# A change to a kernel

A Trainium2 kernel in Tile. Each change is traced through the code before it is run; then its result is given, and at the end why.

## The inputs

From the reference program:

~~~python
D_MODEL = 2048
BATCH = 1
SEQ = 512
DEPTH = 1
CHUNK = 64
MEM_TOKENS = 256
NORM_EPS = 1e-6
GDN_HEAD_DIM = 128
GDN_WIDTH = D_MODEL // 2
GDN_HEADS = GDN_WIDTH // GDN_HEAD_DIM
GDN_CONV = 4
GDN_COLS = 4 * GDN_WIDTH + 2 * GDN_HEADS
RWKV_HEAD_DIM = 64
RWKV_WIDTH = D_MODEL - GDN_WIDTH
RWKV_HEADS = RWKV_WIDTH // RWKV_HEAD_DIM
RWKV_DECAY_RANK = 64
RWKV_AAA_RANK = 64
RWKV_GATE_RANK = 160
RWKV_GN_EPS = 64e-5
RWKV_COLS = 3 * RWKV_WIDTH + RWKV_DECAY_RANK + RWKV_AAA_RANK + RWKV_GATE_RANK
IN_PROJ_COLS = GDN_COLS + RWKV_COLS
XA_HEADS = 4
XA_HEAD_DIM = D_MODEL // XA_HEADS
D_FF = 4 * D_MODEL
kernel_name = "hybrid_gdn_rwkv7_xattn_block"
~~~

The reference program's inputs, by name, type and shape:

~~~text
x: float32 [1, 512, 2048]
mem: float32 [1, 256, 2048]
norm_mix: float32 [1, 2048]
w_in: float32 [1, 2048, 7472]
gdn_conv_w: float32 [1, 4, 3072]
gdn_A_log: float32 [1, 8]
gdn_dt_bias: float32 [1, 8]
gdn_norm_w: float32 [1, 128]
rwkv_mu: float32 [1, 3360]
rwkv_w0: float32 [1, 1024]
rwkv_w2: float32 [1, 64, 1024]
rwkv_a0: float32 [1, 1024]
rwkv_a2: float32 [1, 64, 1024]
rwkv_g2: float32 [1, 160, 1024]
rwkv_k_k: float32 [1, 1024]
rwkv_k_a: float32 [1, 1024]
rwkv_r_k: float32 [1, 16, 64]
rwkv_ln_w: float32 [1, 1024]
rwkv_ln_b: float32 [1, 1024]
w_out: float32 [1, 2048, 2048]
norm_xattn: float32 [1, 2048]
norm_mem: float32 [1, 2048]
xattn_wq: float32 [1, 2048, 2048]
xattn_wk: float32 [1, 2048, 2048]
xattn_wv: float32 [1, 2048, 2048]
xattn_wo: float32 [1, 2048, 2048]
norm_mlp: float32 [1, 2048]
mlp_w_up: float32 [1, 2048, 8192]
mlp_w_down: float32 [1, 8192, 2048]
norm_final: float32 [2048]
~~~

## The kernel

This version passes the check below. Parts that the changes do not touch are left out, as marked.

~~~python
import math
from contextlib import ExitStack
import numpy as np
import concourse.bass as bass
import concourse.tile as tile
from concourse import mybir
F32 = mybir.dt.float32
F32R = mybir.dt.float32r
AF = mybir.ActivationFunctionType
ALU = mybir.AluOpType
AX = mybir.AxisListType
PSUM = bass.MemoryType.PSUM
DRAM = bass.MemoryType.DRAM
P = 128
# ... lines 15 to 22 left out
for _n, _w in (("ident", 128), ("ones", 128), ("mA", 128),
               ("lv64", 2 * 64), ("cen", 64), ("sneg", 128), ("mbias", 128),
# ... lines 25 to 37 left out
def constants():
# ... lines 39 to 43 left out
    put("ident", np.eye(P))
# ... lines 45 to 54 left out
    put("cen", np.tile(np.eye(64) - 1.0 / 64, (2, 1)))
# ... lines 56 to 59 left out
def build(tc, I, out):
    nc = tc.nc
    V, S, GP, PE = nc.vector, nc.scalar, nc.gpsimd, nc.tensor
# ... lines 63 to 68 left out
    pq_cm = tc.tile_pool(name="pq", bufs=1)
    pq = pq_cm.__enter__()
# ... lines 71 to 74 left out
    cst = pq.tile([P, NCST - NC0], F32, name="cst")
# ... lines 76 to 84 left out
    ident, ones = K("ident"), K("ones")
# ... lines 86 to 93 left out
    def psb(nm, tag="mx", bufs=2):
        return tile_of(ps, [P, 512], F32, tag, nm, bufs)
    def mm(o, l, r, start=True, stop=True):
        PE.matmul(o, l, r, start=start, stop=stop)
# ... lines 98 to 100 left out
    def split(src, hi, lo, gain=None):
        if gain is None:
            S.copy(hi, src)
# ... lines 104 to 117 left out
    def wload(src):
        raw = wraw()
        nc.sync.dma_start(raw if len(src.shape) == 2 else raw.rearrange("p (a b) -> p a b", b=P), src)
# ... lines 121 to 123 left out
    def gemm(pt, wsrc, nk, hi, lo):
        for h in range(nk // 8):
            wh, wl = wload(wsrc[:, h * 1024:(h + 1) * 1024] if nk > 8 else wsrc)
            for kk in range(8):
                k = h * 8 + kk
                sl = slice(kk * P, (kk + 1) * P)
# ... lines 130 to 134 left out
    state = {"table": "", "dma": 0.0, "shape": None}
    CROSS = 150.0
    def tile_of(pool, shape, dt, tag, nm, bufs):
        t = pool.tile(shape, dt, tag=tag, name=nm, bufs=bufs)
# ... lines 139 to 157 left out
    DV, AC, GS, TE, SY = (Lane(e, k) for e, k in ((V, "DVE"), (S, "ACT"), (GP, "POOL"), (PE, "PE"), (nc.sync, "SP")))
    def cost(op):
        eng, nm, _, a, k, out, ins, _ = op
        n = out.free_size()
        if eng == "PE":
            l = ins[0]
            if l.dtype == F32R:
                return n * 0.417 + (13.3 if state["shape"] is None else 120.0)
            sh = (l.partition_size(), l.free_size())
            sw = 0 if state["shape"] == sh or sh == (128, 128) else 100
            if nm == "transpose":
                return sw + (110 if sh[0] > 64 else 40)
            if sh == (64, 64):
# ... lines 171 to 176 stand in the diff
                return 60 + 0.3 * n
            if nm == "tensor_scalar":
                return 210 + 0.45 * n
            if nm == "tensor_tensor_scan":
                return 90 + 2.2 * n
            return 190 + 1.05 * n if nm == "scalar_tensor_tensor" else 154 + 1.05 * n
        if eng == "ACT":
            need = {AF.Tanh: "e", AF.Ln: "l", AF.Exp: "e"}.get(a[2] if len(a) > 2 else None)
            return (140 + 0.885 * n + 80 * sum(isinstance(x, bass.AP) for x in k.values())
                    + (40 if len(a) > 2 else 0) + (1283 if need and need != state["table"] else 0))
        if eng == "POOL":
# ... lines 188 to 198 left out
    def issue(op):
# ... lines 200 to 203 left out
        if eng == "SP":
            clock[eng] = t + (620 if any(x.tensor.name[:2] in ("bg", "nd") for x in [out] + ins) else 330)
            size = math.prod(out.shape) * 4
            state["dma"] = max(state["dma"], t + 330) + size / 300
            t, eng = max(state["dma"] + 700, t + 2900) + slack[1], "DMA"
# ... lines 209 to 211 left out
        if eng == "PE":
            state["shape"] = None if ins[0].dtype == F32R else (ins[0].partition_size(), ins[0].free_size())
        if eng == "ACT" and len(a) > 2 and a[2] in (AF.Tanh, AF.Ln, AF.Exp):
            state["table"] = "l" if a[2] == AF.Ln else "e"
# ... lines 216 to 260 left out
        yield AC.activation(o, x, AF.Ln, bias=eps, scale=scale)
# ... lines 262 to 265 left out
    def split_(src, hi, lo, gain=None):
        if gain is None:
            yield AC.copy(hi, src)
# ... lines 269 to 274 left out
    def sums_(pt, which, sq):
        yield lambda: not lock
        lock.append(pt)
        hi, lo = (tile_of(pm, [P, 512], F32R, t, f"{t}_{pt.tensor.name}", 1) for t in ("sumh", "suml"))
        yield from split_(sq, hi, lo)
        yield TE.matmul(pt, which, lo, start=True, stop=False)
        yield TE.matmul(pt, which, hi, start=False, stop=True)
# ... lines 282 to 291 left out
    def tl(tag, w=512, bufs=1, shape=None):
        cnt[0] += 1
        return tile_of(pm, shape or [P, w], F32, tag, f"{tag}_{cnt[0]}", bufs)
# ... lines 295 to 314 left out
    def rawload(i):
# ... lines 316 to 318 left out
        o = raws[i] if len(wq[i][1].shape) == 2 else raws[i].rearrange("p (a b) -> p a b", b=M)
        return SY.dma_start(o, wq[i][1])
    def loader():
        w = nm = 0
        for i, (kind, _) in enumerate(wq):
            yield lambda: i in raws
            if kind == "w":
                if w in (2, 3):
                    hi, lo = (tile_of(pm, [P, 1024], F32R, t, f"w{t}", 1) for t in ("BK", "AR", "GA", "GB")[2 * w - 4:2 * w - 2])
# ... lines 328 to 366 left out
    def xload(k):
        xr[k] = tl(("gq", "gk", "gv", "gz", "gkn", "gqn", "gEs", "gEG", "gqd", "gAq", "gkt", "tA", "E2", "k", "kp", "Kt")[k])
# ... lines 369 to 377 left out
    def xsum():
# ... lines 379 to 388 left out
        pt = psb("pss", "scr", 1)
        yield TE.matmul(pt, ones, acc, start=True, stop=True)
        yield from rsq_(rstd, pt, 1.0 / 2048, b_eps6)
    dp = pq.tile([P, 28], F32, name="dp")
    omu, nA = dp[:, 0:27], dp[:, 27:28]
    hw0, ha0, hka, hgnw, hconv = (cols(n) for n in ("w0", "a0", "ka", "gnw", "conv"))
    onesr = pq.tile([P, P], F32R, name="onesr")
    bonesr = pq.tile([P, P], F32R, name="bonesr")
    def derived():
        yield DV.tensor_scalar(out=omu, in0=cols("mu"), scalar1=-1.0, scalar2=1.0, op0=ALU.mult, op1=ALU.add)
        for t in (hw0, ha0, hka, hgnw, hconv):
            yield DV.tensor_scalar(out=t, in0=t, scalar1=0.5, scalar2=None, op0=ALU.mult)
        yield after("consts")
        yield DV.tensor_copy(onesr, ones)
# ... lines 403 to 408 stand in the diff
    def evict(n, pt):
        yield after("rstd")
        yield lambda: bool(yfree)
        b = yfree.pop(0)
        yield DV.tensor_tensor(out=ybuf[b][:, 3:515], in0=pt, in1=rstd, op=ALU.mult)
        ys[n] = b
        events.add(("py", n))
    def gemm_(pts, his, los, first, nk=KD, left=None):
        w = len(pts)
        for h in range(nk // 8):
            for j in range(w):
                yield half(first + h * w + j)
            for kk in range(8):
                k = h * 8 + kk
                sl = slice(kk * P, (kk + 1) * P)
# ... lines 424 to 426 left out
                for j, pt in enumerate(pts):
                    wh, wl = halves[first + h * w + j]
                    yield TE.matmul(pt, wh[:, sl], his[k], start=(k == 0), stop=False)
                    yield TE.matmul(pt, wh[:, sl], los[k], start=False, stop=False)
                    yield TE.matmul(pt, wl[:, sl], his[k], start=False, stop=(k == nk - 1))
# ... lines 432 to 436 left out
    def projections():
# ... lines 438 to 441 left out
        for n in range(2, NIN):
            if n == NSQ[3] + 3:
# ... lines 444 to 446 left out
                yield TE.matmul(pt[:, 0:M], ones, mc[:, 0:M], start=True, stop=False)
                yield TE.matmul(pt[:, 0:M], ones, mc[:, M:2 * M], start=False, stop=True)
# ... lines 449 to 456 left out
        for i, (n, h) in enumerate(kpo):
# ... lines 458 to 463 left out
            for k in range(8 * h, 8 * h + 8):
                yield lambda: len(mhl) > k
                sl = slice(k % 8 * P, k % 8 * P + P)
                ab = [TE.matmul(pt, wh[:, sl], mhl[k], start=k == 0, stop=k == KD - 1),
                      TE.matmul(pt[:, 0:M], wl[:, sl], mhl[k][:, 0:M], start=False, stop=False)]
# ... lines 469 to 475 left out
        for i in range(2 * KD):
# ... lines 477 to 480 left out
            pts = [psb(f"kq{n}_{g}_{hh}", ("mm", "mg")[hh], 2) for hh in range(2)]
            for hh, pt in enumerate(pts):
                for d in range(4):
                    k = g * 8 + hh * 4 + d
                    sl = slice((hh * 4 + d) * P, (hh * 4 + d + 1) * P)
                    ab = [TE.matmul(pt, wh[:, sl], khl[k], start=d == 0, stop=d == 3),
                          TE.matmul(pt[:, 0:M], wl[:, sl], khl[k][:, 0:M], start=False, stop=False)]
# ... lines 488 to 490 left out
    def kevict(n, pt, hi, lo):
# ... lines 492 to 496 left out
        yield AC.copy(u, pt[:, M:2 * M])
        yield DV.tensor_tensor(out=t, in0=pt[:, 0:M], in1=u, op=ALU.add)
        yield DV.tensor_tensor(out=t, in0=t, in1=mw, op=ALU.mult)
# ... lines 500 to 504 left out
    def qevict(i, pts):
        yield lambda: bool(yfree)
        b = yfree.pop(0)
        for hh, pt in enumerate(pts):
            o = ybuf[b][:, hh * M:(hh + 1) * M]
            yield AC.copy(o, pt[:, 0:M])
# ... lines 511 to 518 left out
        yield DV.scalar_tensor_tensor(out=o, in0=y[:, 3:515], scalar=omu[:, mi:mi + 1],
                                      in1=o, op0=ALU.mult, op1=ALU.add)
        yfree.append(ys.pop(n))
    wa = pq.tile([P, T], F32, name="wa")
    sgh, sgl, sst = (pq.tile([P, T], F32R, name=n) for n in ("sgh", "sgl", "sst"))
    RT = pq.tile([P, 4, 3, 8], F32, name="RT")
    Rd = pd.tile([64, T], F32, name="Rd", tag="Rd")
    def rows():
# ... lines 527 to 529 left out
        g8 = slice(32, 40)
        b8 = slice(64, 72)
        yield after("rstd")
        yield AC.activation(nA, col("alog"), AF.Exp)
        yield DV.tensor_scalar(out=nA, in0=nA, scalar1=-1.0, scalar2=None, op0=ALU.mult)
# ... lines 535 to 542 left out
        yield AC.activation(sg1, sg1, AF.Tanh, scale=0.5)
        yield DV.tensor_scalar(out=sg1, in0=sg1, scalar1=0.5, scalar2=0.5, op0=ALU.mult, op1=ALU.add)
# ... lines 545 to 549 left out
        yield DV.tensor_scalar(out=y2[0:32, :], in0=y2[0:32, :], scalar1=0.5, scalar2=0.5,
                               op0=ALU.mult, op1=ALU.add)
        yield AC.copy(sst[0:32, :], y2[0:32, :])
        yield AC.copy(sst[64:96, :], y2[0:32, :])
        yield DV.tensor_tensor(out=y2[0:32, :], in0=y2[0:32, :], in1=sst[0:32, :].bitcast(F32), op=ALU.subtract)
        yield AC.copy(sst[32:64, :], y2[0:32, :])
        x_, e_ = short(t="st"), tl("gkn")
        yield DV.tensor_scalar(out=x_[g8, :], in0=y2[g8, :], scalar1=col("dtb")[g8, :], scalar2=None, op0=ALU.add)
        yield DV.scalar_tensor_tensor(out=e_[g8, :], in0=x_[g8, :], scalar=-1.0, in1=x_[g8, :],
                                      op0=ALU.mult, op1=ALU.min)
        yield AC.activation(e_[g8, :], e_[g8, :], AF.Exp)
        yield AC.activation(e_[g8, :], e_[g8, :], AF.Ln, bias=b_one[g8, :])
        yield DV.scalar_tensor_tensor(out=x_[g8, :], in0=x_[g8, :], scalar=0.0, in1=e_[g8, :],
                                      op0=ALU.max, op1=ALU.add)
        yield DV.tensor_scalar(out=x_[g8, :], in0=x_[g8, :], scalar1=nA[g8, :], scalar2=None, op0=ALU.mult)
        yield DV.tensor_tensor_scan(out=R[g8, :], data0=rs128[g8, :], data1=x_[g8, :], initial=0.0,
                                    op0=ALU.mult, op1=ALU.add)
# ... lines 567 to 569 left out
        yield DV.tensor_tensor(out=t3[g8], in0=R3[g8, :, P - 1:P].broadcast_to([8, 4, P]),
                               in1=R3[g8], op=ALU.subtract)
        yield AC.activation(R[96:104, :], tail[g8, :], AF.Exp)
        yield DV.tensor_scalar(out=R[b8, :], in0=R[b8, :], scalar1=0.5, scalar2=0.5, op0=ALU.mult, op1=ALU.add)
        pt = psb("prt", "scg", 1)
        for c in range(4):
            yield TE.transpose(pt[:, c * P:(c + 1) * P], R[:, c * P:(c + 1) * P], ident)
        yield SY.dma_start(Rd, R[32:96, :])
        yield DV.tensor_copy(RT, pt.rearrange("p (c a b) -> p c a b", a=4, b=32)[:, :, 1:4, 0:8])
    hA, hB = HALF = slice(0, 64), slice(64, 128)
    solving = []
    TAU = [0] * 4 + [1] * 4
    def pairs(*lists):
# ... lines 583 to 590 stand in the diff
        for y in ybuf:
            yield GS.memset(y[:, 0:3], 0.0)
# ... lines 593 to 600 stand in the diff
            for r0 in range(0, zr.shape[0], P):
                m = min(P, zr.shape[0] - r0)
                yield SY.dma_start(zr[r0:r0 + m], zb[0:m, 0:zr.shape[1]])
    def views(z):
        full = z.rearrange("(g s) -> g s", s=4160)[:, 0:4096].rearrange("g (r c) -> r g c", c=64)
        blk = z.rearrange("(q u) -> q u", u=1040)[:, 0:1024].rearrange("q (r c) -> q r c", c=64)[:, :, 0:16]
        return full, blk
    def inverse_blocks(nm, store, m, tags, temps, ready, out, moved=False):
        np_ = 4 * m
        nd = pd.tile([m * 4160], F32, name=f"nd{nm}", tag=f"nd{nm}")
        full, blk = views(nd)
# ... lines 612 to 617 left out
        yield GS.memset(s1[0:np_, 256:512], 0.0)
        yield GS.memset(s1[0:np_, 256:512:17], 1.0)
        yield SY.dma_start(D, blk)
        for j in range(15):
            w = 15 - j
            t = s2[0:np_, 0:w * (j + 1)].rearrange("p (a b) -> p a b", b=j + 1)
            yield GS.tensor_tensor(out=t, in0=D[:, j, j + 1:16].unsqueeze(2).broadcast_to([np_, w, j + 1]),
                                   in1=Td[:, j:j + 1, 0:j + 1].broadcast_to([np_, w, j + 1]), op=ALU.mult)
            yield GS.tensor_tensor(out=Td[:, j + 1:16, 0:j + 1], in0=Td[:, j + 1:16, 0:j + 1], in1=t, op=ALU.add)
        Ud = D
        yield GS.tensor_copy(Ud, Td.rearrange("p a b -> p b a"))
        solving.pop()
        yield ready
        Tm, Tt = (tl(t)[:, 0:m * 32].rearrange("p (c t) -> p c t", t=64) for t in tags[1:])
        for t, b in (("T", Td), ("U", Ud)):
            yield SY.dma_start(views(bg[m, t])[1], b)
        for t, dst in (("T", Tm), ("U", Tt)):
            full = views(bg[m, t])[0]
            n = m // 2
            for z in (0, 1):
                if t == "T" or not moved:
                    yield SM.dma_start(dst[HALF[z]], full[:, z * n:z * n + n, :])
                else:
                    for c in (0, n // 2):
                        yield SM.dma_start(dst[HALF[z ^ (c > 0)], c:c + n // 2, :],
                                           full[:, z * n + c:z * n + c + n // 2, :])
        out += [Tm, Tt]
    def inverse_levels(nm, Tm, Tt, N3, tags, big):
# ... lines 646 to 648 left out
        def prod(a, b, out, l, r):
            return TE.matmul(out[HALF[b]], l[HALF[a]], r[HALF[a]], start=True, stop=True)
        for l in range(2):
            mk = K("lv64")[:, l * 64:(l + 1) * 64].unsqueeze(1).broadcast_to([P, 2, 64])
            xt = tl(tags[0])
            X = v(xt)
            px = [psb(f"{nm}x{l}", "mg"), psb(f"{nm}w{l}", "mg")]
            pr = lambda c, r: prod(r, r ^ c // 2, col64(px[c // 2], c % 2), N3[:, c, r * 64:r * 64 + 64], Tm[:, c, :])
            yield from pairs([pr(*x) for x in L], [pr(*x) for x in H])
# ... lines 658 to 660 left out
            tx = lambda c, a, b, o, n: prod(a, b, col64(o, n), Tt[:, c, :], X[:, c, :])
            xt_ = lambda c, a, b, o, n: prod(a, b, col64(o, n), X[:, c, :], Tt[:, c, :])
            if l == 0:
                yield from pairs([tx(c, r, r, A, 4 + c) for c, r in L] + [xt_(c, r, r, A, c) for c, r in L + H],
# ... lines 665 to 667 left out
                yield DV.tensor_tensor(out=Tt, in0=Tt, in1=v(A), op=ALU.add)
                for a, b, x in ((hA, hB, 64), (hB, hA, 0)):
                    yield AC.copy(big[b, 2:4, x:x + 64], Tt[a, 2:4])
        yield from pairs([p for c in (0, 1) for p in (tx(c, 0, 0, A, c), xt_(c, 1, 1, A, c))],
                         [p for c in (2, 3) for p in (tx(c, 1, 0, B, c - 2), xt_(c, 0, 1, B, c - 2))])
        for f, pt in ((0, A), (2, B)):
            yield DV.tensor_tensor(out=Tm[hA, f:f + 2], in0=Tm[hA, f:f + 2], in1=v(pt)[hA, 0:2], op=ALU.add)
        for f, pt, x in ((0, A, Tt[hB, 0:2]), (2, B, big[hB, 2:4, 64:128])):
            yield DV.tensor_tensor(out=big[hB, f:f + 2, 64:128], in0=x, in1=v(pt)[hB, 0:2], op=ALU.add)
        ys_ = [prod(0, 1, col64(B, 4 + c), N3[:, c, 64:128], Tm[:, c, :]) for c in range(4)]
        us = [xt_(c, c // 2, 0, (A, B)[c // 2], 2 + c % 2) for c in (0, 2, 1, 3)]
        for p in zip(us, ys_):
            yield from p
        Y = xt[:, 256:512]
        yield DV.tensor_copy(Y[hB], B[hB, 256:512])
        for f, pt, x in ((0, A, Tt[hA, 0:2]), (2, B, big[hA, 2:4, 0:64])):
            yield DV.tensor_tensor(out=big[hA, f:f + 2, 0:64], in0=x, in1=v(pt)[hA, 2:4], op=ALU.add)
        for c in range(4):
            yield TE.matmul(col64(A, 4 + c)[hA], Y[hB, c * 64:(c + 1) * 64], big[hB, c, 64:128], start=True, stop=True)
        yield DV.tensor_copy(big[hA, :, 64:128], v(A[:, 256:512])[hA])
    def rwkv(j):
        base = 3 + 7 * j
        js = slice(j * P, (j + 1) * P)
        lw = tl("lw", P)
        yield SM.dma_start(lw, I["w2a2"][:, js])
        c3 = lambda a: a.rearrange("p (c t) -> p c t", t=64)
# ... lines 694 to 696 left out
        yield [TE.matmul(pW, lw[0:64, :], wa[0:64, :], start=True, stop=True),
               TE.matmul(pA, lw[64:128, :], wa[64:128, :], start=True, stop=True)]
        tw = short()
        yield AC.activation(tw, pW, AF.Tanh, scale=0.5, bias=hw0[:, j:j + 1])
        tA = tl("tA")
        yield AC.activation(tA, pA, AF.Tanh, scale=0.5, bias=ha0[:, j:j + 1])
        yield DV.tensor_scalar(out=tw, in0=tw, scalar1=-0.5 * C, scalar2=-0.5 * C, op0=ALU.mult, op1=ALU.add)
        Lg = short()
        yield DV.tensor_tensor_scan(out=Lg, data0=K("rst64"), data1=tw, initial=0.0, op0=ALU.mult, op1=ALU.add)
        E1 = tl("E1", shape=[P, 8, 65])
        yield DV.memset(E1[:, :, 0:1], 1.0)
        yield AC.activation(E1[:, :, 1:65], c3(Lg), AF.Exp)
        E2 = tl("E2")
        yield AC.activation(E2, Lg, AF.Exp, scale=-1.0)
# ... lines 711 to 713 left out
        yield AC.activation(sq, k_, AF.Square, scale=col("kk", j))
# ... lines 715 to 717 left out
        yield DV.tensor_scalar(out=kp, in0=tA, scalar1=-1.0, scalar2=hka[:, j:j + 1], op0=ALU.add, op1=ALU.mult)
        yield DV.scalar_tensor_tensor(out=kp, in0=kp, scalar=1.0, in1=k_, op0=ALU.add, op1=ALU.mult)
# ... lines 720 to 722 left out
        yield DV.scalar_tensor_tensor(out=kk, in0=k_, scalar=col("kk", j), in1=sq, op0=ALU.mult, op1=ALU.mult)
# ... lines 724 to 727 left out
        if j:
            yield after("po", j - 1)
        lam = tl("lam", 8, 2)
        yield DV.tensor_copy(lam.unsqueeze(2), E1[:, :, 64:65])
        BK = tl("BK", shape=[P, 8, 2, 64])
        kE = short()
        yield DV.scalar_tensor_tensor(out=kE, in0=kk, scalar=0.5, in1=E2, op0=ALU.mult, op1=ALU.mult)
        AR = tl("AR", shape=[P, 8, 2, 64])
        yield DV.scalar_tensor_tensor(out=AR[:, :, 0, :], in0=c3(kk), scalar=-1.0, in1=E1[:, :, 0:64],
                                      op0=ALU.mult, op1=ALU.mult)
        yield DV.tensor_tensor(out=AR[:, :, 1, :], in0=c3(r_), in1=E1[:, :, 1:65], op=ALU.mult)
        for h, a, b in ((hA, 0, 1), (hB, 1, 0)):
            yield DV.scalar_tensor_tensor(out=BK[h, :, a, :], in0=c3(tA)[h], scalar=1.0, in1=c3(kE)[h],
                                          op0=ALU.add, op1=ALU.mult)
            yield DV.tensor_tensor(out=BK[h, :, b, :], in0=c3(kp)[h], in1=c3(E2)[h], op=ALU.mult)
        flat = lambda a: a.rearrange("p a b -> p (a b)")
        G = [tl(f"G{nm}", shape=[P, 8, P]) for nm in "AB"]
        GA, GB = G
        for q in range(2):
            pgs = [psb(f"pg{nm}{j}_{q}") for nm in "AB"]
            for c in range(4):
                for pg, h in zip(pgs[::-1], (hB, hA)):
                    yield TE.matmul(pg[:, c * P:(c + 1) * P], flat(BK[h, q * 4 + c]), flat(AR[h, q * 4 + c]),
                                    start=True, stop=True)
            for pg, g in zip(pgs, G):
                yield DV.tensor_tensor(out=g[:, q * 4:q * 4 + 4, :], in0=pg.rearrange("p (c t) -> p c t", t=P),
                                       in1=K("mA").unsqueeze(1).broadcast_to([P, 4, P]), op=ALU.mult)
        def store(full):
            yield SY.dma_start(full[:, 0:8, :], GA[hA, :, 0:64])
            yield SY.dma_start(full[:, 8:16, :], GB[hB, :, 0:64])
        inv = []
        chain(inverse_blocks(f"ri{j}", store, 16, ("k", "r", "E2"), lambda: (short(), short(240)), lambda: True, inv,
                             True), 1, ("ri", j))
        yield DV.scalar_tensor_tensor(out=kp, in0=r_, scalar=col("rk", j), in1=kp, op0=ALU.mult, op1=ALU.mult)
        pb = psb(f"pb{j}")
        yield from sums_(pb, bonesr, kp)
        if j:
            yield after("end", j - 1)
        bon = tl("bon")
        yield DV.tensor_tensor(out=bon, in0=pb, in1=v_, op=ALU.mult)
        events.add(("bon", j))
        CS = [slice(c * 64, (c + 1) * 64) for c in range(8)]
# ... lines 770 to 783 stand in the diff
        pat = [psb(f"pat{j}"), psb(f"pau{j}", "scr", 1)]
        tr = lambda h, c: prod(h, h ^ TAU[c], pat[TAU[c]][:, CS[c % 4]], AR[:, c, 0, :], ident[:, HALF[h]])
        vs = [prod(h, 1 - h, pv[:, CS[c]], v_[:, CS[c]], K("cen")) for h, c in L4 + H4]
# ... lines 787 to 807 stand in the diff
            yield SL.dma_start(lg[r * 32:r * 32 + 32, P:2 * P], I["g2b"][:, js])
        yield after("ri", j)
        Tt = inv[1]
        Tm = inv[0]
        for l in range(2):
            X = c3(tl("k"))
            mk = K("lv64")[:, l * 64:(l + 1) * 64].unsqueeze(1).broadcast_to([P, 4, 64])
            px = [psb(f"ri{j}x{l}"), psb(f"ri{j}w{l}")]
            pr = lambda h, c: prod(h, h ^ TAU[c], px[TAU[c]][:, CS[c % 4]], G[h][:, c, 0:64], Tm[:, c, :])
            yield from pairs([pr(*x) for x in L4], [pr(*x) for x in H4])
            for f in (0, 1):
                yield DV.tensor_tensor(out=X[:, f * 4:f * 4 + 4], in0=c3(px[f])[:, 0:4], in1=mk, op=ALU.mult)
            p2 = psb(f"ri{j}u{l}")
            up = [prod(h ^ TAU[c], h ^ TAU[c], p2[:, CS[c]], X[:, c, :], Tt[:, c, :]) for h, c in L4 + H4]
            if l == 0:
                p1 = [psb(f"ri{j}s{l}", "scr", 1), psb(f"ri{j}t{l}")]
                pr = lambda h, c: prod(h ^ TAU[c], h, p1[TAU[c]][:, CS[c % 4]], Tt[:, c, :], X[:, c, :])
                yield from pairs([pr(*x) for x in L4] + up, [pr(*x) for x in H4])
                for f in (0, 1):
# ... lines 827 to 851 stand in the diff
        yield AC.copy(lgs[0:96, 0:2 * P], lg[0:96, :])
        yield AC.copy(lgs[96:128, 0:P], lg[96:128, 0:P])
# ... lines 854 to 888 stand in the diff
        pvr = psb(f"pvr{j}", "scr", 1)
        yield from sums_(pvr, bonesr, sq)
        yield from rsq_(sq, pvr, 1.0 / 64, b_gn)
        pg = psb(f"pgt{j}", "scr", 1)
        gh, gl, gs = lgs[:, 0:P], lgs[:, 2 * P:3 * P], lgs[0:96, P:2 * P]
        for n, (l, r) in enumerate(((gh, sgh), (gh, sgl), (gl, sgh), (gs, sst[0:96]))):
            yield TE.matmul(pg, l, r, start=n == 0, stop=n == 3)
        yield DV.tensor_tensor(out=cen, in0=cen, in1=sq, op=ALU.mult)
        yield AC.activation(cen, cen, AF.Identity, scale=col("lnw", j), bias=col("lnb", j))
        yield DV.tensor_tensor(out=cen, in0=cen, in1=bon, op=ALU.add)
        yield DV.tensor_tensor(out=cen, in0=pg, in1=cen, op=ALU.mult)
        events.add(("end", j))
        yield SL.dma_start(mixd[8 + j], cen)
    def gdn(h):
        base = 3 + 7 * h + 3
        gsh = lambda w=512: short(w, "sg")
        c3 = lambda a: a.rearrange("p (c t) -> p c t", t=P)
# ... lines 906 to 919 left out
        def normed(x, bias, tag, nm):
            sq = gsh()
            yield AC.activation(sq, x, AF.Square)
            pn = psb(f"gn{h}_{nm}", "mg")
# ... lines 924 to 931 left out
        yield SL.dma_start(E, Rd[h:h + 1, :].broadcast_to([P, T]))
        yield SL.dma_start(B, Rd[32 + h:33 + h, :].broadcast_to([P, T]))
# ... lines 934 to 937 left out
        yield DV.tensor_copy(eg.unsqueeze(2), c3(EG)[:, :, P - 1:P])
        for c in range(4):
            cs = slice(c * P, (c + 1) * P)
            yield DV.scalar_tensor_tensor(out=E[:, cs], in0=E[:, cs], scalar=RT[:, c, 0, h:h + 1],
# ... lines 942 to 944 left out
        yield GS.tensor_tensor(out=c3(Es), in0=c3(E), in1=K("sneg").unsqueeze(1).broadcast_to([P, 4, P]), op=ALU.mult)
        kn = yield from normed(k_, None, "gkn", 0)
        kb = tl("gk")
        yield DV.tensor_tensor(out=kb, in0=kn, in1=B, op=ALU.mult)
        pkk = psb(f"pkk{h}", "mg")
        for c in range(4):
            cs = slice(c * P, (c + 1) * P)
            yield TE.matmul(pkk[:, cs], kn[:, cs], kb[:, cs], start=True, stop=True)
        NTm = Es
        yield DV.tensor_tensor(out=NTm, in0=pkk, in1=Es, op=ALU.mult)
        def store(full):
            yield SY.dma_start(full[:, 0:4, :], c3(NTm)[hA, :, 0:64])
            yield SY.dma_start(full[:, 4:8, :], c3(NTm)[hB, :, 64:128])
# ... lines 958 to 963 left out
        yield DV.tensor_tensor(out=wd, in0=kb, in1=EG, op=ALU.mult)
        yield DV.tensor_tensor(out=qd, in0=qn, in1=EG, op=ALU.mult)
        pqk = psb(f"pqk{h}", "mg")
        for c in range(4):
            cs = slice(c * P, (c + 1) * P)
            yield TE.matmul(pqk[:, cs], kn[:, cs], qn[:, cs], start=True, stop=True)
        Aq = tl("gAq")
        yield DV.tensor_tensor(out=Aq, in0=pqk, in1=E, op=ALU.mult)
        pkt = psb(f"pkt{h}", "mg")
        for c in range(4):
            cs = slice(c * P, (c + 1) * P)
            yield TE.transpose(pkt[:, cs], kn[:, cs], ident)
        kt = tl("gkt")
        yield DV.tensor_tensor(out=c3(kt), in0=c3(pkt), in1=RT[:, :, 2, h:h + 1].broadcast_to([P, 4, P]), op=ALU.mult)
# ... lines 978 to 980 left out
        for c in range(4):
            cs = slice(c * P, (c + 1) * P)
            yield TE.transpose(pvt[:, cs], v_[:, cs], ident)
        vb = tl("gv")
        yield DV.tensor_tensor(out=c3(vb), in0=c3(pvt), in1=RT[:, :, 1, h:h + 1].broadcast_to([P, 4, P]), op=ALU.mult)
# ... lines 986 to 988 left out
        yield AC.activation(zt, z, AF.Tanh, scale=0.5)
        zs = tl("gz")
        yield DV.scalar_tensor_tensor(out=zs, in0=zt, scalar=1.0, in1=z, op0=ALU.add, op1=ALU.mult)
        yfree.append(ys.pop(base + 3))
        yield after("gi", h)
        Tm, Tt = inv
        N3 = c3(NTm)
        yield from inverse_levels(f"gi{h}", Tm, Tt, N3, ("gkn", "gk", "gqn"), TtG)
        vns, Ss = tl("gE"), tl("gEG")
        for c in range(4):
            cs = slice(c * P, (c + 1) * P)
            r1 = vb[:, cs]
            if c > 0:
                p1 = psb(f"gs1_{h}_{c}", "scg", 1)
                yield TE.matmul(p1[:, 0:P], wd[:, cs], Ss[:, cs], start=True, stop=True)
                r1 = short(P, "sg")
                yield DV.tensor_tensor(out=r1, in0=vb[:, cs], in1=p1[:, 0:P], op=ALU.subtract)
            p2 = psb(f"gs2_{h}_{c}", "scg", 1)
            yield TE.matmul(p2[:, 0:P], TtG[:, c, :], r1, start=True, stop=True)
            yield DV.tensor_copy(vns[:, cs], p2[:, 0:P])
            if c == 3:
                break
            p3 = psb(f"gs3_{h}_{c}", "scg", 1)
            yield TE.matmul(p3[:, 0:P], kt[:, cs], vns[:, cs], start=True, stop=True)
            nx = slice((c + 1) * P, (c + 2) * P)
            if c == 0:
                yield DV.tensor_copy(Ss[:, nx], p3[:, 0:P])
            else:
                yield DV.scalar_tensor_tensor(out=Ss[:, nx], in0=Ss[:, cs], scalar=eg[:, c:c + 1], in1=p3[:, 0:P],
                                              op0=ALU.mult, op1=ALU.add)
        po = psb(f"gpo{h}", "scg", 1)
        for c in range(4):
            cs = slice(c * P, (c + 1) * P)
            yield TE.matmul(po[:, cs], vns[:, cs], Aq[:, cs], start=True, stop=c == 0)
            if c > 0:
                yield TE.matmul(po[:, cs], Ss[:, cs], qd[:, cs], start=False, stop=True)
        o = tl("gkt")
        yield AC.copy(o, po)
# ... lines 1027 to 1031 left out
        yield DV.tensor_tensor(out=o, in0=o, in1=sq, op=ALU.mult)
        yield DV.scalar_tensor_tensor(out=o, in0=o, scalar=hgnw, in1=zs, op0=ALU.mult, op1=ALU.mult)
# ... lines 1034 to 1060 left out
    def memnorm(pt, mw):
# ... lines 1062 to 1064 left out
        yield AC.copy(mrs, mw)
# ... lines 1066 to 1102 left out
    HA, HB = slice(0, M), slice(M, 2 * M)
    comb = [[None] * 8 for _ in range(7)]
    B11, T1, T2, T3, T4, B22, B21 = range(7)
    def put(i, k, src):
        t = comb[i][k]
        S.copy(t[:, HA], src)
# ... lines 1109 to 1125 left out
    def strassen(nm, pool, src, ks, done, used=None, first=False, wide=(), sums=None):
        w = len(ks) * P
        def raw(p_, tag, bufs, i):
            cnt[0] += 1
            r = p_.tile([P, 1024], F32, tag=tag, name=f"{tag}_{cnt[0]}", bufs=bufs)[:, 0:w] \
                if p_ is pw else p_.tile([P, pool[1]], F32, tag=tag, name=f"{tag}_{cnt[0]}", bufs=bufs)[:, 0:w]
# ... lines 1132 to 1134 left out
        def product(i, tag, a):
# ... lines 1136 to 1139 left out
            pt = psb(f"{nm}_{i}", tag)
            pa_ = pt[:, HA]
            last = len(ks) - 1
            for zs in (range(last), range(last, last + 1)) if first else (range(last + 1),):
                for z in zs:
                    k, sl = ks[z], slice(z * P, z * P + P)
# ... lines 1146 to 1159 left out
        def add(o, a, b, op=ALU.add):
# ... lines 1161 to 1172 left out
        p1 = product(B11, "mx", a11)
        c1 = sums[0] if sums else sl2()
        c11, c12 = u1, u4 = c1[:, HA], c1[:, HB]
        S.copy(u1, p1[0])
        for x in p1[1:]:
# ... lines 1178 to 1204 left out
        p3 = product(B22, "mg", s4)
        plus(c12, u4, p3)
# ... lines 1207 to 1218 left out
    def spread(*which):
        for i, k in which:
            comb[i][k] = (btile if k < 3 or i == B21 and k < 6 else act_tile)(f"ob{i}_{k}")
# ... lines 1222 to 1232 left out
    def vmultiply(s):
        kind, n, h = vsteps[s]
        wh, wl = wts.pop(s)
        if kind == "v":
# ... lines 1237 to 1239 left out
            for k in range(h * 8, h * 8 + 8):
                sl = slice(k % 8 * P, k % 8 * P + P)
# ... lines 1242 to 1247 left out
        if h == 0:
            banks[n] = [psb(f"vo{n}_{mt}", ("mg", "mm")[n % 2]) for mt in range(2)]
        for mt in range(2):
            for e in range(2):
                d = h * 2 + e
                sl = slice(e * 512, e * 512 + 512)
# ... lines 1254 to 1258 left out
    def leave(s):
# ... lines 1260 to 1262 left out
        if kind == "v":
# ... lines 1264 to 1268 left out
            S.copy(u, pt[:, M:2 * M])
# ... lines 1270 to 1273 left out
        for mt, pt in enumerate(banks.pop(n)):
            ev = sl2()
            S.copy(ev, pt)
# ... lines 1277 to 1287 left out
    for s in range(64):
        items = [(i, k) for i, k in made_at.get(s, ())]
        for i, k in items:
            comb[i][k] = (btile if k < 3 or i == B21 and k < 6 else act_tile)(f"ob{i}_{k}")
# ... lines 1292 to 1302 left out
        for t, x in srcs:
            S.copy(t[:, HA], x)
# ... lines 1305 to 1364 left out
    prob = [btile(f"pr{m}", F32) for m in range(16)]
# ... lines 1366 to 1368 left out
    def attend(pt, wh, wl, half):
        for kk in range(4 * half, 4 * half + 4):
            sl = slice(kk * P, (kk + 1) * P)
# ... lines 1372 to 1375 left out
    def softmax(t):
        g, pts, probs = turn[0]
        mx, nb, sm = (pl.tile([P, 2], F32, tag=f"{x}1", name=f"{x}{g}_{t}", bufs=4) for x in ("mx", "nb", "sm"))
# ... lines 1379 to 1381 left out
        for e, pr in enumerate(prs):
            S.activation(pr, pts[t][:, e * M:(e + 1) * M], AF.Exp, bias=nb[:, e:e + 1], scale=rcol[:, t:t + 1],
                         accum_out=sm[:, e:e + 1])
        V.reciprocal(out=sm, in_=sm)
        for e, pr in enumerate(prs):
            V.tensor_scalar(out=pr, in0=pr, scalar1=sm[:, e:e + 1], scalar2=None, op0=ALU.mult)
        probs += prs
    def turned():
        g, _, probs = turn.pop(0)
        for e in range(2):
            for mt in range(2):
                pt = psb(f"ptr{g}_{e}_{mt}", "mm", 2)
                for t in range(4):
                    PE.transpose(pt[:, t * P:(t + 1) * P], probs[t * 2 + e][:, mt * P:(mt + 1) * P], ident)
                kk = (g * 2 + e) * 2 + mt
                S.copy(phi[kk], pt)
                V.tensor_tensor(out=plo[kk], in0=pt, in1=phi[kk].bitcast(F32), op=ALU.subtract)
    for g in range(2):
        banks = (("mm", 2), ("mg", 2), ("mg", 2), ("mm", 2)), (("scr", 1), ("scg", 1), ("mx", 2), ("mx", 2))
        pts = [psb(f"sc{g}_{t}", *banks[g][t]) for t in range(4)]
# ... lines 1402 to 1436 left out
    def alloc(ks):
        for i in range(7):
            for k in ks:
                made[0] += 1
                comb[i][k] = (act_tile if made[0] <= 32 else btile)(f"cb{i}_{k}")
# ... lines 1442 to 1489 left out
    for p in range(32):
# ... lines 1491 to 1496 left out
        def used(i):
# ... lines 1498 to 1501 left out
            if 3 < p < 8 and i == T1:
                c = slice((p - 4) * P, (p - 3) * P)
# ... lines 1504 to 1515 left out
        strassen(f"up{p}", (pu, 1024), [I["w_up"][p, i] for i in range(4)], list(range(8)), square, used, p == 0,
                 range(7) if 0 < p < 31 else ())
    dcomb = {e: {i: [] for i in (T1, T2, T3, T4)} for e in range(1, 7)}
    def downpair(e, k):
# ... lines 1520 to 1530 left out
        for j, r in enumerate((a, b)):
# ... lines 1532 to 1534 left out
            for half, t in zip(uhl, (hi, lo)):
# ... lines 1536 to 1538 left out
        for i, src, x, y in ((T1, HA, a[:, HB], a[:, HA]), (T2, HA, b[:, HB], a[:, HA]),
                             (T3, HB, b[:, HB], a[:, HB]), (T4, HA, b[:, HA], a[:, HA])):
            sub(a[:, src], x, y)
            t = btile(f"dt{i}_{f}")
# ... lines 1543 to 1551 left out
    def downunit(e, g, aside):
# ... lines 1553 to 1560 left out
        def product(i, a, tag):
            hi, lo = wsplit()
            split(a, hi, lo)
            pt = psb(f"d{e}_{g}_{i}", tag, 2)
            for q in range(2):
                o = pt[:, q * M:q * M + M]
                for k in range(4):
                    sl = slice(q * 512 + k * P, q * 512 + k * P + P)
# ... lines 1569 to 1574 left out
        two = lambda a: a.rearrange("p (q t) -> p q t", t=M)
# ... lines 1576 to 1583 left out
        p1 = product(B11, a11, "mm")
# ... lines 1585 to 1589 left out
        S.copy(u1, p1)
        add(0, HA, p1)
# ... lines 1592 to 1601 left out
        p3 = product(B22, a12, "mx")
# ... lines 1603 to 1606 left out
        add(0, HB, p3)
# ... lines 1608 to 1622 left out
    for e in range(7):
        uh, ul = uhl[0][e * 8:], uhl[1][e * 8:]
        for g in range(4):
# ... lines 1626 to 1628 left out
            else:
                for n in range(4 * g, 4 * g + 4):
                    pt = psb(f"dn{e}_{n}", "mm", 2)
                    gemm(pt, I["w_dn"][e, n], 8, uh, ul)
                    V.tensor_tensor(out=hres[n], in0=hres[n], in1=pt, op=ALU.add)
                    for _ in range(2):
                        next(beside, None)
            for _ in beside:
# ... lines 1637 to 1643 left out
    def multiply(s):
# ... lines 1645 to 1648 left out
        for k in range(8):
            sl = slice(k * P, k * P + P)
# ... lines 1651 to 1680 left out
    for s in range(32):
# ... lines 1682 to 1698 left out
        for _ in range((s > 18) + (18 < s < 24)):
# ... lines 1700 to 1704 left out
    for b in range(2):
        c = slice(M + b * P, M + b * P + P)
# ... lines 1707 to 1710 left out
    row = psb("row")
    diag = sl2(M)
    V.tensor_scalar(out=diag[:, 0:P], in0=ident, scalar1=rcol[:, 0:1], scalar2=None, op0=ALU.mult)
    S.activation(diag[:, P:M], ident, AF.Copy, scale=rcol[:, 1:2])
    mm(row[:, HA], ones, diag)
    S.copy(rstd[:, HB], row[:, HA])
    done = sorted([(7 * i, i) for i in range(NGP)] + [(4 * (i - NGP), i) for i in range(NGP, KD)])
    for i, (_, n) in enumerate(done):
# ... lines 1719 to 1728 left out
def layout(inputs):
# ... lines 1730 to 1736 left out
    def tiles(w):
        kd, nd = w.shape[0] // P, w.shape[1] // P
# ... lines 1739 to 1747 left out
    for j in range(8):
        s = slice(j * P, (j + 1) * P)
# ... lines 1750 to 1753 left out
    def put(name, arr, rows=slice(0, P)):
# ... lines 1755 to 1776 left out
    put("dtb", a["gdn_dt_bias"][0].reshape(8, 1), slice(32, 40))
# ... lines 1778 to 1816 left out
~~~

## The check

Each version is built for the chip and then run in the instruction-level simulator with its race detector on. The run must end, and the outputs must be finite and agree with the reference within bounds. A version can fail by a data race, a semaphore race, a deadlock, NaN or inf, wrong values, a read of memory that it has not written, or a refusal by the build. The simulator fills memory that was never written with NaN and refuses most reads of bytes that still belong to an earlier tile. Tile gives a tile its slot at its first write; tiles of one tag take their slots in the order in which the code first writes them, while other ready work may be reordered; a deadlock over slots is found when the kernel is built.

## Change 1, to the kernel above

~~~diff
--- before.py
+++ after.py
@@ -171,6 +171,8 @@
                 return sw + (32 if op[5].tensor.name[:2] in ("ri", "gi", "pa", "pv", "pu", "pw", "pk", "po", "pp") else 59)
             if sh[0] < 128 and n == 512:
                 return sw + 530
+            if sh == (128, 64):
+                return sw + (100 if state["shape"] != sh else 60)
             return sw + (115 if sh[0] < 128 and n == 128 else 2 * max(n * 0.84, 114))
         if eng == "DVE":
             if nm == "memset":
@@ -403,6 +405,7 @@
         yield DV.memset(bonesr.bitcast(F32), 0.0)
         for h in (slice(0, 64), slice(64, 128)):
             yield DV.tensor_copy(bonesr[h, h], ones[h, h])
+            yield DV.tensor_copy(eye[h], ident[h, h])
     ybuf = [pm.tile([P, 515], F32, name=f"y{i}") for i in range(NY)]
     yfree = list(range(NY))
     ys = {}
@@ -583,8 +586,11 @@
         for i in range(0, max(map(len, lists)), 2):
             for l in lists:
                 yield from l[i:i + 2]
-    WTz = pq.tile([P, 7, P], F32, name="WTz")
-    BTz = pq.tile([P, 7, P], F32, name="BTz")
+    WTs = pq.tile([P, 7, 64], F32, name="WTs")
+    Wn = pq.tile([P, 7, 64], F32, name="Wn")
+    Mc = pq.tile([P, 6, 64], F32, name="Mc")
+    BKB = pq.tile([P, 512], F32, name="BKB")
+    eye = pq.tile([P, 64], F32, name="eye")
     TtG = pq.tile([P, 4, P], F32, name="TtG")
     bg = {(m, t): pd.tile([m * 4160], F32, name=f"bg{m}{t}", tag=f"bg{m}{t}") for m in (16, 8) for t in "TU"}
     def zeros():
@@ -593,8 +599,6 @@
         zb = tl("v")
         yield DV.memset(zb, 0.0)
         yield lambda: len(xhi) == KD
-        yield GS.memset(WTz, 0.0)
-        yield GS.memset(BTz, 0.0)
         yield GS.memset(TtG, 0.0)
         for (n, t), z in bg.items():
             zr = z.rearrange("(r c) -> r c", r=130)
@@ -770,14 +774,13 @@
         L4, H4 = [(h, c) for c in range(4) for h in (0, 1)], [(h, c) for c in range(4, 8) for h in (0, 1)]
         def prod(a, b, out, l, r):
             return TE.matmul(out[HALF[b]], l[HALF[a]], r[HALF[a]], start=True, stop=True)
-        Kt = tl("Kt")
+        BKt = [tl("Kt"), BKB]
         pks = [psb(f"pk{nm}_{j}") for nm in "AB"]
         for c in range(8):
             for h, pk in zip((hB, hA), pks[::-1]):
                 yield TE.transpose(pk[:, CS[c]], flat(BK[h, c]), ident[h, h])
-        for h, x, y, pk in ((hA, 0, hB, pks[0]), (hB, 64, hA, pks[1])):
-            yield AC.copy(BTz[h, :, x:x + 64], c3(pk)[h, 0:7])
-            yield AC.copy(Kt[y], pk[y])
+        for t, pk in zip(BKt, pks):
+            yield AC.copy(t, pk)
         if j:
             yield after("end", j - 1)
         pv = psb(f"pv{j}")
@@ -787,21 +790,18 @@
         yield from pairs([tr(*x) for x in L4], vs)
         yield from (tr(*x) for x in H4)
         UV = tl("BK", shape=[P, 2, 512])
-        U, VV = UV[:, 0], UV[:, 1]
-        yield AC.copy(VV, pv)
+        for h in (0, 1):
+            yield AC.copy(UV[HALF[1 - h], h], pv[HALF[1 - h]])
         At = tl("kp")
         for f in (0, 1):
             yield AC.copy(At[:, f * 256:f * 256 + 256], pat[f][:, 0:256])
-        pak, pkv = [psb(f"pak{j}"), psb(f"pal{j}", "scr", 1)], psb(f"pkv{j}")
-        kv = lambda h, c: prod(1 - h, 1 - h ^ (1 - TAU[c]), pak[1 - TAU[c]][:, CS[c % 4]], G[h][:, c, 0:64], VV[:, CS[c]])
-        yield from pairs([kv(*x) for x in H4], [kv(*x) for x in L4] +
-                         [prod(1 - h, h, pkv[:, CS[c]], Kt[:, CS[c]], VV[:, CS[c]]) for h, c in (L4 + H4)[:14]])
+        pak = [psb(f"pak{j}"), psb(f"pal{j}", "scr", 1)]
+        kv = lambda h, c: prod(1 - h, 1 - h ^ (1 - TAU[c]), pak[1 - TAU[c]][:, CS[c % 4]], G[h][:, c, 0:64], UV[:, h, CS[c]])
+        yield from pairs([kv(*x) for x in H4], [kv(*x) for x in L4])
         AkV = tl("tA")
         for f in (0, 1):
             yield AC.copy(AkV[:, f * 256:f * 256 + 256], pak[1 - f][:, 0:256])
         Qs = tl("Qs")
-        yield DV.tensor_tensor(out=c3(Qs)[:, 1:8], in0=c3(pkv)[:, 0:7],
-                               in1=lam[:, 0:7].unsqueeze(2).broadcast_to([P, 7, 64]), op=ALU.mult)
         lg = tl("lg", 2 * P)
         yield SL.dma_start(lg[:, 0:P], I["g2a"][:, js])
         for r in range(3):
@@ -827,25 +827,32 @@
                     c = slice(f * 4, f * 4 + 4)
                     yield DV.tensor_tensor(out=Tm[:, c], in0=Tm[:, c], in1=c3(p1[f])[:, 0:4], op=ALU.add)
             else:
-                pov = psb(f"pov{j}")
-                yield from pairs(up, [prod(1 - h, h, pov[:, CS[c]], VV[:, CS[c]], G[h][:, c, 64:128]) for h, c in L4 + H4])
+                yield from pairs([p for p, (h, c) in zip(up, L4 + H4) if c < 4], [p for p, (h, c) in zip(up, L4 + H4) if c > 3])
             yield DV.tensor_tensor(out=Tt, in0=Tt, in1=c3(p2), op=ALU.add)
-        ov = tl("Kt")
-        SWAP = ((slice(0, P), slice(0, P), slice(0, 256)), (hA, hB, slice(256, 512)), (hB, hA, slice(256, 512)))
-        for o, i, c in SWAP:
-            yield AC.copy(ov[i if c.start else o, c], pov[o, c])
         pq_ = [psb(f"pu{j}"), psb(f"pwt{j}")]
-        pr = lambda h, c: (prod(h ^ TAU[c], h, pq_[TAU[c]][:, CS[c % 4]], Tt[:, c, :], AkV[:, CS[c]]),
-                           prod(h ^ TAU[c], h, pq_[TAU[c]][:, CS[c % 4 + 4]], At[:, CS[c]], Tt[:, c, :]))
-        l, r = ([p for x in z for p in pr(*x)] for z in (L4, H4))
-        yield from pairs(l[0::2] + l[5::2], r[0::2] + r[1::2])
-        for h in (0, 1):
-            for f in (0, 1):
-                c = slice(f * 4 or 1, f * 4 + 4)
-                yield AC.copy(WTz[HALF[h], c.start - 1:c.stop - 1, h * 64:h * 64 + 64],
-                              c3(pq_[f])[HALF[h], c.start - f * 4 + 4:8])
+        u0 = lambda h, c: prod(h ^ TAU[c], h, pq_[TAU[c]][:, CS[c % 4]], Tt[:, c, :], AkV[:, CS[c]])
+        wn = lambda h, c: prod(h ^ TAU[c], h, pq_[TAU[c]][:, CS[4 + (c - 1 if c < 4 else c - 4)]], Tt[:, c, :], At[:, CS[c]])
+        hs = lambda f, *cs: [f(h, c) for c in cs for h in (0, 1)]
+        yield from pairs(hs(u0, 0, 1, 2, 3) + hs(wn, 1, 2, 3), hs(u0, 4, 5, 6, 7) + hs(wn, 4, 5, 6, 7))
         for f in (0, 1):
-            yield DV.tensor_copy(U[:, f * 256:f * 256 + 256], pq_[f][:, 0:256])
+            for h in (0, 1):
+                yield DV.tensor_copy(UV[HALF[h], h, f * 256:f * 256 + 256], pq_[f][HALF[h], 0:256])
+            yield AC.copy(Wn[:, 3 * f:4 * f + 3], c3(pq_[f])[:, 4:7 + f])
+        pd_, pm_ = psb(f"pkv{j}"), psb(f"pmc{j}")
+        for c in range(7):
+            for h in (0, 1):
+                yield TE.matmul(pd_[HALF[h], CS[c]], BKt[h][:, CS[c]], UV[:, h, CS[c]], start=True, stop=True)
+        yield DV.tensor_tensor(out=c3(Qs)[:, 1:8], in0=c3(pd_)[:, 0:7],
+                               in1=lam[:, 0:7].unsqueeze(2).broadcast_to([P, 7, 64]), op=ALU.mult)
+        for c in range(1, 7):
+            for h in (0, 1):
+                yield prod(h, h, pm_[:, CS[c - 1]], Wn[:, c - 1, :], BKt[h][:, CS[c]])
+        pw_ = psb(f"pwn{j}", "scr", 1)
+        for c in range(1, 8):
+            for h in (0, 1):
+                yield prod(h, h, pw_[:, CS[c - 1]], Wn[:, c - 1, :], eye)
+        yield AC.copy(WTs, c3(pw_)[:, 0:7])
+        yield DV.tensor_tensor(out=Mc, in0=c3(pm_)[:, 0:6], in1=eye.unsqueeze(1).broadcast_to([P, 6, 64]), op=ALU.add)
         if j < 7:
             chain(rwkv(j + 1), 3)
         lgs = tile_of(pm, [P, 3 * P], F32R, "lgs", f"lgs{j}", 1)
@@ -854,35 +861,29 @@
         yield DV.tensor_tensor(out=lgs[:, 2 * P:3 * P], in0=lg[:, 0:P], in1=lgs[:, 0:P].bitcast(F32), op=ALU.subtract)
         yield DV.tensor_tensor(out=lgs[64:96, P:2 * P], in0=lg[64:96, P:2 * P], in1=lgs[64:96, P:2 * P].bitcast(F32),
                                op=ALU.subtract)
-        for c in range(7):
-            if c > 0:
-                p1 = psb(f"rs1_{j}_{c}", "scr", 1)
-                yield TE.matmul(p1[:, 0:64], WTz[:, c - 1, :], Qs[:, CS[c]], start=True, stop=True)
-                yield DV.tensor_tensor(out=U[:, CS[c]], in0=p1[:, 0:64], in1=U[:, CS[c]], op=ALU.add)
+        for c in range(1, 7):
             p3 = psb(f"rs3_{j}_{c}", "scr", 1)
-            lm, nx = lam[:, c:c + 1], CS[c + 1]
-            if c > 0:
-                yield DV.scalar_tensor_tensor(out=Qs[:, nx], in0=Qs[:, CS[c]], scalar=lm, in1=Qs[:, nx],
-                                              op0=ALU.mult, op1=ALU.add)
-            yield TE.matmul(p3[:, 0:64], BTz[:, c, :], U[:, CS[c]], start=True, stop=True)
-            yield DV.scalar_tensor_tensor(out=Qs[:, nx], in0=p3[:, 0:64], scalar=lm, in1=Qs[:, nx],
-                                          op0=ALU.mult, op1=ALU.add)
-        p1 = psb(f"rs1_{j}_7", "scr", 1)
-        yield TE.matmul(p1[:, 0:64], WTz[:, 6, :], Qs[:, CS[7]], start=True, stop=True)
-        yield DV.tensor_tensor(out=U[:, CS[7]], in0=p1[:, 0:64], in1=U[:, CS[7]], op=ALU.add)
+            yield [prod(h, h, p3[:, 0:64], Mc[:, c - 1, :], Qs[:, CS[c]]) for h in (0, 1)]
+            yield DV.scalar_tensor_tensor(out=Qs[:, CS[c + 1]], in0=p3[:, 0:64], scalar=lam[:, c:c + 1],
+                                          in1=Qs[:, CS[c + 1]], op0=ALU.mult, op1=ALU.add)
         if j < 7:
             yield after("front", j + 1)
-        pos = [psb(f"po{j}", "scr", 1), psb(f"pp{j}")]
-        oq = lambda h, c: TE.matmul(pos[TAU[c]][HALF[h ^ TAU[c]], CS[c % 4]], Qs[HALF[h], CS[c]], AR[HALF[h], c, 1, :],
-                                    start=c in (3, 7), stop=False)
-        ou = lambda h, c: TE.matmul(pos[TAU[c]][HALF[h ^ TAU[c]], CS[c % 4]], U[HALF[h], CS[c]],
-                                    G[h][HALF[h], c, 64:128], start=False, stop=c in (3, 7))
-        of = lambda f, *cs: [f(h, c) for c in cs for h in (0, 1)]
-        yield from pairs(of(oq, 7, 6, 5, 4), of(oq, 3, 2, 1) + of(ou, 0))
-        yield from pairs(of(ou, 4, 5, 6, 7), of(ou, 1, 2, 3))
+        p1 = psb(f"pp{j}", "scr", 1)
+        for c in range(1, 8):
+            for h in (0, 1):
+                yield prod(h, h, p1[:, CS[c]], WTs[:, c - 1, :], Qs[:, CS[c]])
+        po = psb(f"po{j}")
+        for c in range(7, 0, -1):
+            for h in (0, 1):
+                yield TE.matmul(po[HALF[h], CS[c]], Qs[HALF[h], CS[c]], AR[HALF[h], c, 1, :], start=c == 7, stop=False)
+        for h in (0, 1):
+            u = UV[HALF[h], h, 64:512]
+            yield DV.tensor_tensor(out=u, in0=p1[HALF[h], 64:512], in1=u, op=ALU.add)
+        for c in range(8):
+            for h in (0, 1):
+                yield TE.matmul(po[HALF[h], CS[c]], UV[:, h, CS[c]], G[h][:, c, 64:128], start=False, stop=c == 7)
         cen = short(t="st")
-        for o, i, c in SWAP:
-            yield DV.tensor_tensor(out=cen[o, c], in0=pos[c.start > 0][i, 0:256], in1=ov[i, c], op=ALU.add)
+        yield DV.tensor_copy(cen, po)
         events.add(("po", j))
         sq = tl("Qs")
         yield AC.activation(sq, cen, AF.Square)
~~~

### Trace

1. The hunks, in order.
- `cost`: a branch for a stationary shape `(128, 64)`; the estimate only.
- `derived()`: adds `DV.tensor_copy(eye[h], ident[h, h])` for both halves.
- `pq` tiles: `WTz`, `BTz` go; `WTs`, `Wn` [P,7,64], `Mc` [P,6,64], `BKB` [P,512], `eye` [P,64] come.
- `zeros()`: two memsets go.
- Transposes `pks` are copied whole to `BKt = [tl("Kt"), BKB]`.
- `UV[:, h]` becomes per head: V in half 1-h, U in half h; `pkv` and the early `Qs` write go.
- `pov`, `ov` go; new banks `pd_`, `pm_` (tag "mx"), `pw_` ("scr"); `wn` replaces the transposed product.
- The chunk loop becomes one pair of matmuls into `p3` ("scr").
- Output: `p1` ("scr"), one bank `po` ("mx"), `cen` copied from it.

2. Space and first writes. Removed from `pq`: 2 × 7 × 128 × 4 = 7168 bytes per partition. Added: 1792 + 1792 + 1536 + 2048 + 256 = 7424, so 256 bytes more; the total cannot be formed. `eye` is written in both halves in `derived()`, after `after("consts")`. The start of the chains is left out, so its order before `rwkv` is not printed. The removed memsets served the block-diagonal `WTz` and `BTz`, which no printed line now names.

3. `UV`. `AC.copy(UV[HALF[1 - h], h], pv[HALF[1 - h]])` puts V of head h in half 1-h, where `prod(h, 1 - h, pv...)` wrote it. `kv` reads `UV[:, h, CS[c]]` in rows 1-h, which matches. `DV.tensor_copy(UV[HALF[h], h, f*256:...], pq_[f][HALF[h], 0:256])` fills half h for f = 0, 1, all 512 columns. Both halves are written before the 128-row matmul into `pd_`.

4. Row order in `pd_`. For head A `BK[hA, c]` is [B, K], so the transpose holds B in partitions 0-63 and K in 64-127; `UV[:, 0]` holds U then V. For head B the order is [K, B] against V then U. The product is BᵀU0 + KᵀV for both heads, scaled by `lam[:, 0:7]` into chunks 1 to 7 of `Qs`.

5. `wn` columns. c = 1, 2, 3 go to `CS[4]`, `CS[5]`, `CS[6]` of `pq_[0]`; c = 4..7 go to `CS[4]`..`CS[7]` of `pq_[1]`. The copy for f = 0 is `Wn[:, 0:3]` from blocks 4:7, for f = 1 `Wn[:, 3:7]` from blocks 4:8. `Wn[:, c-1]` is chunk c, and the unwritten block 7 of `pq_[0]` is not read.

6. Algebra. `Wn` = Ttᵀ·At, the transpose of the old Atᵀ·Tt. `pm_` = Wnᵀ·Bt, `Mc` = I + Wnᵀ·Bt, and Mcᵀ·Q = Q + Btᵀ·(Wn·Q). The old loop gave lam·(Q + Btᵀ·(U0 + Wn·Q)) plus the KV term, the same sum. `WTs` = Wnᵀ, so `p1` = Wn·Q, added to U for chunks 1 to 7.

7. Written-bits in `po`. The first matmuls, c = 7, carry `start=True`, once for h = 0 (partitions 0-63) and once for h = 1 (64-127). The Trainium skill, PSUM — Partial Sum Buffer, states that a first matmul clears the bits of the whole bank on the quadrants it writes. Chunks 6..1 then overwrite, the second loop adds on 1..7 and overwrites chunk 0. The values are right.

8. Slots. On "mx" (2 slots): `pq_` is read out before `pd_` and `pm_` are first written, and `po` follows their readers. On "scr": `p1[0]`, `pw_`, six `p3`, `p1`, `pvr`, each read before the next is written. `tl("Kt")` now lives until `pm_`, which precedes `chain(rwkv(j + 1), 3)`, so the next j finds the slot free.

9. Row tiles and banks. Can two PE writes from different row tiles meet in one bank? The Trainium skill, PSUM — Partial Sum Buffer, quotes the vendor's guide that different row tiles cannot access one bank at the same time and that software must synchronise them. Its measurement concerns one bank × quadrant; different quadrants ran clean for pairs of engines. Tile gives two PE instructions queue order only. The hazard to look for is therefore rows 0-63 and rows 64-127 writing the same output half of one bank with nothing ordering the two writes.

10. 64-row pairs. `pm_`, `pw_`, `p3`, `p1` and the first `po` loop use `prod(h, h, ...)`: rows h write output half h. In each bank quadrants 0-1 receive row tile A alone and quadrants 2-3 row tile B alone. For `pq_[0]` (TAU 0) rows h write half h; for `pq_[1]` (TAU 1) rows h^1 write half h, for `u0` and `wn` alike. Each bank × quadrant has one row tile, which is the purpose of the `TAU` split.

11. `p2` at l = 1. `up` is `prod(h ^ TAU[c], h ^ TAU[c], p2...)`, so rows and output half agree for every c. The new `pairs` order gives c = 0, 4, 1, 5, ...; c = 0, h = 0 and c = 4, h = 1 both use rows 0-63 into half A. No quadrant sees two row tiles. `pak` loses only its filler: `pak[0]` (c ≥ 4) has rows 1-h into half 1-h, `pak[1]` rows 1-h into half h.

12. The new 128-row matmuls. `pd_` takes only 128-row writes. `po` mixes: the first loop ends with c = 1, h = 0 (rows 0-63 into half A) and h = 1 (rows 64-127 into half B); the second begins with c = 0, h = 0, rows 0-127 into half A. A 128-row matmul shares array rows with both earlier ones. It also reads `UV[:, 0, CS[0]]`, bytes 0:64, which the DVE adds on `64:512` do not write, so a wait on them is not certain for c = 0. The Trainium skill, TensorE: Matmul & The Clock Gate, gives concurrency for matmuls in distinct row groups and states that matmuls start and end in program order. The only earlier writer of half A used rows 0-63, which overlap rows 0-127, so it is not a distinct row group. From c = 1 the operand comes from the DVE add, which waits on all of `p1`. This is a possible flag, not a shown conflict.

13. Operands. The DVE instructions on `pd_`, `pm_`, `p3`, `p1` take one PSUM input each. In the `u` add, input and output start in the same half. `G[h][:, c, 64:128]` is read in all 128 rows, written whole under `mA`; the old code used half h with U and half 1-h with V, the same pairing. `G` and `AR` stay guarded by `after("po", j - 1)`.

14. Weighing. Values, first writes and slots close. The riskiest new access is the first 128-row matmul into `po` directly behind the 64-row pair; it is closed by `po[HALF[h], ...]` being written earlier only from rows `HALF[h]`, which the later matmul also occupies. Smaller risks are 256 more bytes of SBUF and the unprinted order of `eye`. The version is expected to pass.

Verdict before the run: it passes the check (chance of passing: 66 in 100).

### Result

The version passed the check.

## Why change 1 passed

A near version failed with a data race:

~~~text
PsumBankConflict: PSUM bank conflict (core 0): PE WRITE(pwn0_1430) and the earlier PE WRITE(pwn0_1430) both use PSUM bank 4, partitions 0-31, and nothing orders them: the earlier instruction is PE instruction #692 and engine PE is only synchronized with PE instructions through #671. PSUM collision: two Tensor Engine matmuls from different row tiles (stationary operands at SBUF partitions 64 and 0, tiling mode 64x64) write the same PSUM bank quadrant (partitions 0-63 and 0-63) without ordering. The PE array runs different row tiles of one tiling mode concurrently; on trn2 this is NRT error 1004 (PSUM_COLLISION) at 4 or more fp32 columns per matmul and silently wrong sums at 1-2 columns.
[cut]
~~~

From that version to this one:

~~~diff
--- before.py
+++ after.py
@@ -588,5 +588,5 @@
                 yield from l[i:i + 2]
     WTs = pq.tile([P, 7, 64], F32, name="WTs")
-    Wn = pq.tile([P, 6, 64], F32, name="Wn")
+    Wn = pq.tile([P, 7, 64], F32, name="Wn")
     Mc = pq.tile([P, 6, 64], F32, name="Mc")
     BKB = pq.tile([P, 512], F32, name="BKB")
@@ -831,16 +831,12 @@
             yield DV.tensor_tensor(out=Tt, in0=Tt, in1=c3(p2), op=ALU.add)
         pq_ = [psb(f"pu{j}"), psb(f"pwt{j}")]
-        pw_ = psb(f"pwn{j}", "scr", 1)
         u0 = lambda h, c: prod(h ^ TAU[c], h, pq_[TAU[c]][:, CS[c % 4]], Tt[:, c, :], AkV[:, CS[c]])
-        wn = lambda h, c: prod(h ^ TAU[c], h, pq_[TAU[c]][:, CS[4 + (c - 1) % 3]], Tt[:, c, :], At[:, CS[c]])
-        wt = lambda h, c: prod(h ^ TAU[c], h, pw_[:, CS[c - 1]], At[:, CS[c]], Tt[:, c, :])
+        wn = lambda h, c: prod(h ^ TAU[c], h, pq_[TAU[c]][:, CS[4 + (c - 1 if c < 4 else c - 4)]], Tt[:, c, :], At[:, CS[c]])
         hs = lambda f, *cs: [f(h, c) for c in cs for h in (0, 1)]
-        yield from pairs(hs(u0, 0, 1, 2, 3) + hs(wn, 1, 2, 3) + hs(wt, 1, 2, 3),
-                         hs(wt, 4, 5, 6, 7) + hs(u0, 4, 5, 6, 7) + hs(wn, 4, 5, 6))
+        yield from pairs(hs(u0, 0, 1, 2, 3) + hs(wn, 1, 2, 3), hs(u0, 4, 5, 6, 7) + hs(wn, 4, 5, 6, 7))
         for f in (0, 1):
             for h in (0, 1):
                 yield DV.tensor_copy(UV[HALF[h], h, f * 256:f * 256 + 256], pq_[f][HALF[h], 0:256])
-            yield AC.copy(Wn[:, 3 * f:3 * f + 3], c3(pq_[f])[:, 4:7])
-        yield AC.copy(WTs, c3(pw_)[:, 0:7])
+            yield AC.copy(Wn[:, 3 * f:4 * f + 3], c3(pq_[f])[:, 4:7 + f])
         pd_, pm_ = psb(f"pkv{j}"), psb(f"pmc{j}")
         for c in range(7):
@@ -852,4 +848,9 @@
             for h in (0, 1):
                 yield prod(h, h, pm_[:, CS[c - 1]], Wn[:, c - 1, :], BKt[h][:, CS[c]])
+        pw_ = psb(f"pwn{j}", "scr", 1)
+        for c in range(1, 8):
+            for h in (0, 1):
+                yield prod(h, h, pw_[:, CS[c - 1]], Wn[:, c - 1, :], eye)
+        yield AC.copy(WTs, c3(pw_)[:, 0:7])
         yield DV.tensor_tensor(out=Mc, in0=c3(pm_)[:, 0:6], in1=eye.unsqueeze(1).broadcast_to([P, 6, 64]), op=ALU.add)
         if j < 7:
~~~

The rule comes from the message: 64x64 matmuls from different row tiles must not write one PSUM bank quadrant unordered. The Trainium skill, PSUM — Partial Sum Buffer, words it per bank and measured it per bank × quadrant; the message flags the quadrant.

The near version broke it in `wt`: `prod(h ^ TAU[c], h, pw_[:, CS[c - 1]], At[:, CS[c]], Tt[:, c, :])` sends all seven chunks into the single bank `pwn0_1430`. Output partitions 0-63 (h = 0) take rows 0-63 for c = 1..3 and rows 64-127 for c = 4..7, and `pairs` interleaves the two lists. That matches the stationary partitions 64 and 0 in the message; only `wt` writes that tile, so the pair is one `wt` from each list. Before the change, this product went to `pq_[TAU[c]]`, one bank per `TAU` value.

This version drops `wt`, extends `wn` to chunk 7 inside `pq_[TAU[c]]`, and forms `WTs` by `prod(h, h, pw_[:, CS[c - 1]], Wn[:, c - 1, :], eye)`, where rows and output half agree. The mix of 64-row and 128-row writes in `po` was not flagged; on a chip it is not run.

The trace in hindsight. The forecast was right. Steps 9 and 10 decided it: `pw_`, `pm_`, `p3` and `p1` use `prod(h, h, ...)` and `pq_` is split by `TAU`, the risk that the near version's conflict confirms. No step that the verdict rests on is false. Step 12 writes bytes 0:64 for what are columns 0:64 of `UV[:, 0]`, and step 10 lists the first `po` loop under `prod(h, h, ...)`, although that loop calls `TE.matmul` directly with the same halves. Step 14 ranked the 128-row matmul into `po` as riskiest; the evidence points to `pw_`. Step 2 rested on left-out lines for the space total and the order of `eye`, and step 12 on an inference about overlapping row groups. The pass settles the 256 added bytes at the build and, for the simulator only, `eye` and the `po` mix.

To carry over. When 64-row matmuls are gathered into one PSUM bank, list for each output half the start partition of the stationary operand over every loop index. A half that receives both 0 and 64 needs its matmuls rewritten to one start partition, a separate bank or an ordering between the writes.
